# A change to a kernel

A Trainium2 kernel in Tile. Each change is traced through the code before it is run; then its result is given, and at the end why.

## The inputs

From the reference program:

~~~python
D_MODEL = 1024
BATCH = 1
SEQ = 1024
DEPTH = 1
D_MIX = D_MODEL
D_A = D_MIX // 2
D_B = D_MIX - D_A
HEAD_DIM = 64
N_GROUPS_A = D_A // HEAD_DIM
N_GROUPS_B = D_B // HEAD_DIM
K_SHORT = 3
K_CONFORMER = 31
K_FFN = 3
D_FF = 2816
D_IN = 3 * D_A + 2 * D_B
RMS_EPS = 1e-6
LN_EPS = 1e-5
DEPTH_2 = 2
N_A = DEPTH_2 // 2
N_B = DEPTH_2 - N_A
EXPAND = 2
A_WIDTH = EXPAND * D_MODEL
POOL_WINDOWS = (2, 4, 8, 16)
N_POOL_GROUPS = len(POOL_WINDOWS)
GROUP_WIDTH = A_WIDTH // N_POOL_GROUPS
N_HEADS = D_MODEL // HEAD_DIM
N_KV_HEADS = max(1, N_HEADS // 8)
GQA_GROUPS = N_HEADS // N_KV_HEADS
B_WIDTH = N_HEADS * HEAD_DIM
WINDOW = 128
BLOCK = 128
N_BUCKETS = 32
MAX_DISTANCE = 128
EPS = 1e-6
NEG_INF = -1e30
_drawn_inputs = setup_inputs
def setup_inputs(seed=0):
    out = dict(first_inputs(seed))
    for name, value in second_inputs(seed + 1).items():
        if name != "x":
            out[name + "_2"] = value
    return out
def setup_inputs(seed=0):
    import zlib
    import numpy as np
    out = dict(_drawn_inputs(seed))
    spreads = {}
    factors = {'conv_b_b': 4.085,
     'ln_b_b': 7.492,
     'norm_g_2': 4.152,
     'ada_b_2': 3.799,
     'a_scale_2': 3.038,
     'kv_norm_g_2': 8.0,
     'kv_ada_b_2': 8.0,
     'b_sinks_2': 64.0,
     'rel_bias_2': 3.25}
    for name, (base, spread) in spreads.items():
        noise = np.random.default_rng([zlib.crc32(name.encode()), seed]).standard_normal(out[name].shape)
        drawn = base * np.exp(spread * noise) if base else spread * noise
        out[name] = __import__('jax').numpy.asarray(drawn.astype(out[name].dtype))
    for name, factor in factors.items():
        out[name] = (out[name] * factor).astype(out[name].dtype)
    return out
~~~

## The kernel

This version passes the check below. Parts that the changes do not touch are left out, as marked.

~~~python
import math
from collections import deque
from contextlib import ExitStack
import numpy as np
import concourse.bass as bass
import concourse.tile as tile
from concourse import mybir
from concourse._compat import with_exitstack
F32 = mybir.dt.float32
F32R = mybir.dt.float32r
ACTF = mybir.ActivationFunctionType
ALU = mybir.AluOpType
T = 1024
D = 1024
NK = 8
CH = 512
NC = 2
D_FF = 2816
NF = D_FF // 128
EPS = 1e-6
LN_EPS = 1e-5
WINDOWS = (2, 4, 8, 16)
# ... lines 23 to 32 stand in the diff
    ("norm_mix_g", 8), ("conv_a_w", 12), ("conv_b_w", 124), ("conv_b_b", 4), ("ln_b_g", 4),
    ("ln_b_b", 4), ("norm_ffn_g", 8), ("conv_ffn_w", 3 * NF), ("norm_final_g", 8), ("c_2", 8),
    ("norm_g_2", 16), ("ada_b_2", 48), ("a_scale_2", 16), ("kv_norm_g_2", 8), ("kv_ada_b_2", 16),
    ("final_g_2", 8),
)
VEC_OFF = {}
NVEC = 0
for _n, _w in VEC_FIELDS:
    VEC_OFF[_n] = NVEC
    NVEC += _w
@with_exitstack
def kernel_body(ctx: ExitStack, tc: tile.TileContext, a: dict, out: bass.AP):
    nc = tc.nc
    PE, ACT, DVE, POOL = nc.tensor, nc.scalar, nc.vector, nc.gpsimd
    NS = 92
    const = ctx.enter_context(tc.tile_pool(name="const", bufs=1))
    slots = ctx.enter_context(tc.tile_pool(name="slots", bufs=NS))
    psum_ctx = ExitStack()
    banks = {"p": psum_ctx.enter_context(tc.tile_pool(name="psa", bufs=6, space=bass.MemoryType.PSUM))}
    conv_ps = psum_ctx.enter_context(tc.tile_pool(name="psc", bufs=1, space=bass.MemoryType.PSUM))
    dram = ctx.enter_context(tc.tile_pool(name="dram", bufs=1, space=bass.MemoryType.DRAM))
    small = ctx.enter_context(tc.tile_pool(name="small", bufs=6))
    wide_ctx = ExitStack()
    wide = wide_ctx.enter_context(tc.tile_pool(name="wide", bufs=8))
    late = {}
    def S(name="s", dtype=F32):
        return slots.tile([128, CH], dtype, tag="S", name=name)
    def L(name="l", dtype=F32):
        return wide.tile([128, 1060], dtype, tag="L", name=name)
    def P(name="p"):
        return banks["p"].tile([128, CH], F32, tag="P", name=name)
    def r32(t):
        return t.bitcast(F32)
    ctx.enter_context(tc.manual_schedule())
# ... lines 67 to 70 left out
    neghalf = const.tile([128, 8], F32, name="neghalf")
    modv = const.tile([128, 64], F32, name="modv")
    gain = const.tile([128, 24], F32, name="gain")
    cact = const.tile([128, 8], F32, name="cact")
    rcnt = const.tile([128, 16], F32, name="rcnt")
    kvb = const.tile([128, 2], F32, name="kvb")
    sink4 = const.tile([128, N_HEADS], F32, name="sink4")
    def V(name, i):
        o = VEC_OFF[name] + i
        return vec[:, o:o + 1]
    seq = []
    def col(name, e):
        seq.append((name, e))
    gate, val, cg, hh_, bg_ = 16, 12, 8, 0, 4
    for part, j in ((gate, 0), (val, 0), (gate, 1), (val, 1), (cg, 0), (hh_, 0), (bg_, 0), (gate, 2), (val, 2),
                    (cg, 1), (hh_, 1), (bg_, 1), (gate, 3), (val, 3), (cg, 2), (hh_, 2), (cg, 3), (hh_, 3),
                    (bg_, 2), (bg_, 3)):
# ... lines 88 to 102 stand in the diff
        col("a_w_in_2", 16 + 4 * g)
        if g > 0:
            col("a_w_out_2", 4 * g - 2)
            col("a_w_out_2", 4 * g - 1)
        col("a_w_in_2", 16 + 4 * g + 1)
        col("a_w_group_2", 2 * g)
        col("a_w_in_2", 16 + 4 * g + 2)
        if g < 3:
            col("a_w_out_2", 4 * g)
            col("a_w_out_2", 4 * g + 1)
        col("a_w_in_2", 16 + 4 * g + 3)
        col("a_w_group_2", 2 * g + 1)
    for i in range(12, 16):
        col("a_w_out_2", i)
    col("w_kv_2", 0)
    col("w_kv_2", 1)
    qz = [("q", 0), ("q", 1), ("z", 0), ("q", 2), ("z", 1), ("q", 3), ("z", 2), ("q", 4), ("z", 3),
          ("q", 5), ("z", 4), ("q", 6), ("z", 5), ("q", 7), ("z", 6), ("z", 7)]
    for kind, j in qz:
        col("b_w_in_2", j + (8 if kind == "z" else 0))
    for i in range(8):
        col("b_w_out_2", i)
    raw, wts = {}, {}
    st = {"dma": 0, "split": 0, "pos": 0}
    on_split = {}
    def w_dma_half(i, h):
        name, u = seq[i]
        t = S("raw")
        nc.sync.dma_start(out=t, in_=a[name][u, :, h * CH:(h + 1) * CH])
        raw.setdefault(i, []).append(t)
    def w_dma(i):
        for h in range(2):
            w_dma_half(i, h)
    def w_split_half(i, h, on_dve=False):
        t = raw[i][h]
        hi, lo = S("whi", F32R), S("wlo", F32R)
        (DVE.tensor_copy if on_dve else ACT.copy)(hi, t)
        (DVE if on_dve else POOL).tensor_tensor(lo, t, r32(hi), ALU.subtract)
        hs, ls = wts.setdefault(i, ([], []))
# ... lines 142 to 147 stand in the diff
            w_split_half(i, h, on_dve)
        del raw[i]
    def ahead(dma_to, split_to):
        while st["dma"] < min(dma_to, len(seq)):
            w_dma(st["dma"])
            st["dma"] += 1
        while st["split"] < min(split_to, len(seq)):
# ... lines 155 to 166 stand in the diff
            begin += [at] * n
        else:
            n = skewed.get((name, u), 1)
# ... lines 170 to 176 stand in the diff
        for what, ptr, f in (("dma", "dma", w_dma), ("split", "split", w_split)):
            while st[ptr] < len(seq) and begin[st[ptr]] < clock["now"] + clock[what]:
                f(st[ptr])
                st[ptr] += 1
    def need(name, u):
        i = st["pos"]
        assert seq[i] == (name, u), (seq[i], name, u)
        st["pos"] += 1
# ... lines 185 to 190 stand in the diff
        for g in list(chains):
            try:
                next(g)
            except StopIteration:
                chains.remove(g)
        back(nbg)
    def back(n):
        for _ in range(min(n, len(bg))):
            bg.popleft()()
    def launch(g):
        next(g)
        chains.append(g)
        return g
    def finish(g):
        if g in chains:
            for _ in g:
                pass
            chains.remove(g)
    def mm_col(ps, W, H, c):
        hs, ls = W
        n = 0
        for k in range(NK):
            if k == 4:
                pump()
            sl = slice((k % 4) * 128, (k % 4) * 128 + 128)
            for wt, hh in ((hs, H[0]), (hs, H[1]), (ls, H[0])):
                PE.matmul(ps, lhsT=wt[k // 4][:, sl], rhs=hh[k, c], start=(n == 0), stop=(n == 23))
                n += 1
        tick(24)
    def mm_row(ps, Ws, acts, d, c):
        n, last = 0, 3 * len(Ws) - 1
        sl = slice((d % 4) * 128, (d % 4) * 128 + 128)
        for (hs, ls), (ah, al) in zip(Ws, acts):
            for wt, hh in ((hs, ah), (hs, al), (ls, ah)):
                PE.matmul(ps, lhsT=wt[d // 4][:, sl], rhs=hh[c], start=(n == 0), stop=(n == last))
                n += 1
        tick(last + 1)
    def mm_rows_late(Ws, acts, ds, c, evac):
        pss = [P() for _ in ds]
        for part, f in ((slice(0, -1), True), (slice(-1, None), False)):
            for d, ps in zip(ds, pss):
                n, last = 0, 3 * len(Ws[part]) - 1
                sl = slice((d % 4) * 128, (d % 4) * 128 + 128)
                for (hs, ls), (ah, al) in zip(Ws[part], acts[part]):
                    for wt, hh in ((hs, ah), (hs, al), (ls, ah)):
                        PE.matmul(ps, lhsT=wt[d // 4][:, sl], rhs=hh[c], start=(f and n == 0),
                                  stop=(not f and n == last))
                        n += 1
                tick(last + 1)
                if f:
                    pump(2)
                else:
                    evac(d, c, ps)
    def block_sums(acc, n, y=None):
        t = L("tr") if n > CH else S("tr")
        if y is None:
            y = small.tile([128, 32], F32, tag="bsum", name="bsum", bufs=3)[:, 0:n // 32]
        DVE.transpose(t[:, 0:n], acc[:, 0:n])
        DVE.tensor_reduce(y, t[:, 0:n].rearrange("p (b j) -> p b j", j=32), mybir.AxisListType.X, ALU.add)
        return y
    def quad_sums(y):
        ps = P("sums")
        n = y.shape[1]
        PE.matmul(ps[:, 0:n], lhsT=quad, rhs=y, start=True, stop=True)
        return ps
    def tok_sums(y, scale, eps=None, groups=1):
        ps = quad_sums(y)
        outs = []
        w = y.shape[1] // groups
        for g in range(groups):
            r = small.tile([128, 4], F32, tag="r", name="r")[:, 0:w // 4]
            for n in range(4):
                q = slice(32 * n, 32 * n + 32)
                src = ps[q, g * w + n:(g + 1) * w:4]
# ... lines 265 to 271 left out
    def diag(r):
        w = r.shape[1]
        rh = small.tile([128, 4], F32R, tag="rh", name="rh", bufs=3)[:, 0:w]
        rl = small.tile([128, 4], F32, tag="rl", name="rl", bufs=3)[:, 0:w]
        DVE.tensor_copy(rh, r)
        DVE.tensor_tensor(rl, r, r32(rh), ALU.subtract)
        d = S("dh", F32R)[:, 0:w * 128], S("dl", F32R)[:, 0:w * 128]
        for b in range(w):
            DVE.tensor_scalar(d[0][:, b * 128:(b + 1) * 128], ident, r32(rh)[:, b:b + 1], None, ALU.mult)
            ACT.activation(d[1][:, b * 128:(b + 1) * 128], ident, ACTF.Copy, scale=rl[:, b:b + 1])
        return d
    def spread(d):
        ps = P("spread")[:, 0:d[0].shape[1]]
        PE.matmul(ps, lhsT=ones, rhs=d[0], start=True, stop=False)
        PE.matmul(ps, lhsT=ones, rhs=d[1], start=False, stop=True)
        return ps
# ... lines 288 to 292 left out
    def inv_rms(y, n, eps):
        return power(tok_sums(y, 1.0 / n, eps)[0])
    later = deque()
    def sq_into(acc, x, first, scale=None, eng=None):
# ... lines 297 to 308 left out
    def split_scaled(x, g):
        hi, lo = S("hhi", F32R), S("hlo", F32R)
        ACT.activation(hi, x, ACTF.Copy, scale=g)
        later.append(lambda: DVE.scalar_tensor_tensor(lo, x, g, r32(hi), ALU.mult, ALU.subtract))
        return hi, lo
    def split(x, lo_eng=None):
        hi, lo = S("ahi", F32R), S("alo", F32R)
        ACT.copy(hi, x)
        (lo_eng or POOL).tensor_tensor(lo, x, r32(hi), ALU.subtract)
        return hi, lo
    R = {}
    def rms_chain(acc, c, key, w0, wd, w1):
        y = block_sums(acc, CH)
        for _ in range(w0):
            yield
        r = inv_rms(y, D, EPS)
        for _ in range(wd):
            yield
        d = diag(r)
        for _ in range(w1):
            yield
        ps = spread(d)
        t = S("R")
        ACT.copy(t, ps)
        R[key, c] = t
# ... lines 334 to 336 left out
    H = ({}, {})
# ... lines 338 to 361 left out
    acc = S("ss")
# ... lines 363 to 374 left out
        H[0][k, 1], H[1][k, 1] = split_scaled(xin[k, 1], V("norm_mix_g", k))
# ... lines 376 to 397 left out
    def start_conv_b(j):
# ... lines 399 to 403 left out
        def tap(k, lo, hi):
            if k == 1 and lo == 0:
                h["ps"] = conv_ps.tile([128, T], F32, tag="cps", name="cps")
            src = acc_t[j] if k == 1 else h["ps"]
            dst = acc_t[j] if k == 30 else h["ps"]
# ... lines 409 to 434 left out
    def evac_h(j, c, ps):
# ... lines 436 to 442 left out
        if c == 1:
            x = prod.pop(j)
            for cc in range(NC):
                y = S("ca")
                ACT.activation(y, x[:, cc * CH:(cc + 1) * CH], ACTF.Copy, scale=V("conv_a_w", j))
                for k in (1, 2):
                    t = S("cat")
                    ACT.activation(t, x[:, cc * CH + k:(cc + 1) * CH + k], ACTF.Copy,
                                   scale=V("conv_a_w", k * 4 + j))
# ... lines 452 to 454 left out
    def conv3(x, w):
        y = L("c3")
        ACT.activation(y[:, 0:T], x[:, 0:T], ACTF.Copy, scale=w(0))
        DVE.scalar_tensor_tensor(y[:, 0:T], x[:, 1:1 + T], w(1), y[:, 0:T], ALU.mult, ALU.add)
        DVE.scalar_tensor_tensor(y[:, 0:T], x[:, 2:2 + T], w(2), y[:, 0:T], ALU.mult, ALU.add)
        return y
    ACTS_H, ACTS_L = {}, {}
    def put_act(key, c, hl):
        ACTS_H.setdefault(key, [None, None])[c] = hl[0]
        ACTS_L.setdefault(key, [None, None])[c] = hl[1]
    def get_acts(keys):
        return [(ACTS_H[k], ACTS_L[k]) for k in keys]
    def drop_acts(keys):
        for k in keys:
            del ACTS_H[k], ACTS_L[k]
# ... lines 470 to 476 left out
        ps = P()
# ... lines 478 to 484 left out
    def ln_chain(c, w):
# ... lines 486 to 491 left out
        for _ in range(w[0]):
            yield
        d = diag(tok_sums(y, 1.0 / 512)[0])
        for _ in range(w[1]):
            yield
        ps = spread(d)
# ... lines 498 to 505 left out
        for _ in range(w[2]):
            yield
        r = inv_rms(y, 512, LN_EPS)
        for _ in range(w[3]):
            yield
        d = diag(r)
        for _ in range(w[4]):
            yield
        ps = spread(d)
        for j in range(4):
            t = acc_t[j][:, cs]
            DVE.scalar_tensor_tensor(t, t, V("ln_b_g", j), ps, ALU.mult, ALU.mult)
            ACT.activation(t, t, ACTF.Silu, bias=V("ln_b_b", j))
            put_act(("y", 4 + j), c, split(t))
    ln = {}
    def start_ln(c):
        ln[c] = launch(ln_chain(c, WAIT[f"ln{c}"]))
    NB_A = 4
    first = [(e, need("w_in", e)) for e in queue_in[:2]]
    late_ev = [do_in(e, W, 0, 0) for e, W in first]
    acc1 = S("ss")
    ACT.activation(acc1, xin.pop((0, 1)), ACTF.Square)
    sqs = []
    for k in range(1, NK):
        sqs.append(S("sq"))
        ACT.activation(sqs[-1], xin.pop((k, 1)), ACTF.Square)
    for f in lows[:3]:
        f()
    first.append((queue_in[2], need("w_in", queue_in[2])))
    late_ev.append(do_in(first[2][0], first[2][1], 0, 0))
    for f in lows[3:]:
        f()
    for t in sqs[5:]:
        POOL.tensor_tensor(sqs[4], sqs[4], t, ALU.add)
    for t in sqs[:5]:
        DVE.tensor_tensor(acc1, acc1, t, ALU.add)
    del sqs
    ch1 = launch(rms_chain(acc1, 1, "mix", *WAIT["mix1"]))
    for n, (e, W) in enumerate(first):
        late_ev.append(do_in(e, W, 1, 0))
        if n == 0:
            finish(ch)
            for f in late_ev[:3]:
                f and f()
    finish(ch1)
    for f in late_ev[3:]:
        f and f()
    del first
    X = {}
    for e in queue_in[3:]:
        W = need("w_in", e)
        for c in range(NC):
            do_in(e, W, c, NB_A)
    del H
    def load_x2(c):
        for k in range(NK):
            t = S("x")
            nc.sync.dma_start(out=t, in_=a["xT"][k * 128:(k + 1) * 128, c * CH:(c + 1) * CH])
            X[k, c] = t
    load_x2(0)
    load_x2(1)
    Ws = [need("w_out", i) for i in range(4)]
    acts = get_acts([("y", j) for j in range(4)])
    def evac_ya(d, c, ps):
        t = S("yo")
        ACT.copy(t, ps)
        POOL.tensor_tensor(X[d, c], X[d, c], t, ALU.add)
    mm_rows_late(Ws, acts, range(4), 0, evac_ya)
    for c, d in [(0, d) for d in range(4, NK)] + [(1, d) for d in range(NK)]:
        ps = P()
        mm_row(ps, Ws, acts, d, c)
        pump()
        evac_ya(d, c, ps)
        back(3)
# ... lines 580 to 589 stand in the diff
            ps = P()
            mm_row(ps, Ws, acts, d, c)
            pump()
# ... lines 593 to 602 stand in the diff
    sections = ([("ada", 0, s) for s in range(3)] + [("kv", 0, s) for s in range(2)]
                + [("ada", 1, s) for s in range(3)])
# ... lines 605 to 610 stand in the diff
            nc.sync.dma_start(out=t[:, 0:D], in_=src[k * 128:(k + 1) * 128, s * D:(s + 1) * D])
            h[k] = t
# ... lines 613 to 624 stand in the diff
            for n in range(4):
                q = slice(32 * n, 32 * n + 32)
# ... lines 627 to 639 stand in the diff
    def ada_all():
        for i in range(8):
            yield from ada_section(i)
        for o, sc, g in ((0, 1, VEC_OFF["norm_g_2"]), (8, 6, VEC_OFF["norm_g_2"] + 8),
                         (16, 4, VEC_OFF["kv_norm_g_2"])):
            DVE.scalar_tensor_tensor(gain[:, o:o + 8], modv[:, sc * 8:sc * 8 + 8], 1.0, vec[:, g:g + 8],
                                     ALU.add, ALU.mult)
# ... lines 647 to 672 stand in the diff
        for d in range(NK):
            for c in range(NC):
                ps = P()
                mm_row(ps, Ws, acts, d, c)
                if c == 1:
# ... lines 678 to 685 stand in the diff
        relb = small.tile([32, 16], F32, tag="relb", name="relb", bufs=1)
        nc.sync.dma_start(out=oneh[0:32, 0:384], in_=a["onehot"])
        nc.sync.dma_start(out=relb, in_=a["rel_bias_2"])
        nc.sync.dma_start(out=bmask[0:16, 0:384], in_=a["bandmask"])
        nc.sync.dma_start(out=sink4, in_=a["b_sinks_2"].to_broadcast([128, N_HEADS]))
        bias_io["t"] = (oneh, bmask, relb)
    def bias_rows():
        oneh, bmask, relb = bias_io.pop("t")
        ps = P("bias")
        PE.matmul(ps[0:16, 0:384], lhsT=relb, rhs=oneh[0:32, 0:384], start=True, stop=True)
        bdiag = S("bdiag")
        DVE.scalar_tensor_tensor(bdiag[0:16, 0:384], ps[0:16, 0:384], -1.0, bmask[0:16, 0:384],
# ... lines 698 to 743 stand in the diff
        Ws = [need(name, u) for u in units]
        acts = get_acts([(key, u) for u in units])
        for c in range(NC):
            for d in range(NK):
                ps = P()
                mm_row(ps, Ws, acts, d, c)
                pump()
                evac(d, c, ps)
            flush()
            after(c)
        drop_acts([(key, u) for u in units])
    ssa, ssb = {}, {}
    H = ({}, {})
    def evac_last_ffn(d, c, ps):
        x = X[d, c]
        DVE.tensor_tensor(x, ps, x, ALU.add)
# ... lines 760 to 763 left out
        sq_into(ssb[c], x, d == 0, V("norm_final_g", d), POOL)
    def make_h(c, ps, goff, shoff, on_pool, pause):
        def low(k, u, hi):
            lo = S("hlo", F32R)
            DVE.scalar_tensor_tensor(lo, u, modv[:, shoff + k:shoff + k + 1], r32(hi), ALU.add, ALU.subtract)
            H[0][k, c], H[1][k, c] = hi, lo
        prev = None
        for k in range(NK):
            u = S("hu")
            DVE.scalar_tensor_tensor(u, X[k, c], gain[:, goff + k:goff + k + 1], ps, ALU.mult, ALU.mult)
# ... lines 774 to 777 left out
            if k in on_pool:
                ACT.activation(u, u, ACTF.Identity, bias=sh)
                H[0][k, c], H[1][k, c] = split(u)
            else:
                hi = S("hhi", F32R)
                ACT.activation(hi, u, ACTF.Identity, bias=sh)
                prev = (k, u, hi)
            if k in pause:
                yield
        if prev:
            low(*prev)
    def chain_pool(c, w0, wd, w1):
        y = small.tile([128, 32], F32, tag="bsum", name="bsum", bufs=3)
        block_sums(ssa[c], CH, y[:, 0:16])
        block_sums(ssb[c], CH, y[:, 16:32])
        for _ in range(w0):
            yield
        m, r = tok_sums(y, 1.0 / D, EPS, 2)
        DVE.scalar_tensor_tensor(r, m, EPS, r, ALU.mult, ALU.add)
        r2 = power(r)
        r1 = power(m)
        for _ in range(wd):
            yield
        d2 = diag(r2)
        d1 = diag(r1)
        for _ in range(w1):
            yield
        yield from make_h(c, spread(d2), 0, MOD_SH0, *SPREAD[f"pool{c}"])
        yield
        r1b = S("R1")
        ACT.copy(r1b, spread(d1))
        for k in range(NK):
            def upd(k=k):
# ... lines 811 to 817 stand in the diff
    def evac_u(e, c, ps):
        if c == 0:
            t = L("up")
            POOL.memset(t[:, 0:16], 0.0)
            up_t[e] = t
        t = up_t[e]
        ACT.copy(t[:, 16 + c * CH:16 + (c + 1) * CH], ps)
        if c == 1:
            pool_p(e)
    PP_H, PP_L = {}, {}
    def pool_p(e):
        w = WINDOWS[e // 4]
        u = up_t.pop(e)
        s, m = u, 1
        while m < w:
            n = L("ps")
            if 2 * m < w:
                POOL.memset(n[:, 0:16], 0.0)
            DVE.tensor_tensor(n[:, 16:16 + T], s[:, 16:16 + T], s[:, 16 - m:16 - m + T], ALU.add)
            s, m = n, 2 * m
        f = small.tile([128, 16], F32, tag="fix", name="fix")
        DVE.tensor_tensor(f[:, 0:w - 1], s[:, 16:16 + w - 1], rcnt[:, 0:w - 1], ALU.mult)
        DVE.tensor_tensor(f[:, 0:w - 1], f[:, 0:w - 1], u[:, 16:16 + w - 1], ALU.subtract)
        DVE.scalar_tensor_tensor(s[:, 16:16 + T], s[:, 16:16 + T], 1.0 / w, u[:, 16:16 + T],
                                 ALU.mult, ALU.subtract)
        DVE.tensor_copy(s[:, 16:16 + w - 1], f[:, 0:w - 1])
        for c in range(NC):
            hi, lo = split(s[:, 16 + c * CH:16 + (c + 1) * CH])
            PP_H[e % 4, c], PP_L[e % 4, c] = hi, lo
    def evac_z(i, c, ps):
        t = S("sz")
        ACT.activation(t, ps, ACTF.Silu)
        sz[i, c] = t
    def do_z(i):
        W = need("a_w_in_2", 16 + i)
        for c in range(NC):
            ps = P()
            mm_col(ps, W, H, c)
            pump(2)
            evac_z(i, c, ps)
    def do_gm(g, hh):
        hs, ls = need("a_w_group_2", 2 * g + hh)
        for jj in range(2):
            i = 4 * g + 2 * hh + jj
            for c in range(NC):
                ps = P()
                n = 0
                for k in range(4):
                    o = (k % 2) * 256 + jj * 128
                    for wt, hx in ((hs, PP_H), (hs, PP_L), (ls, PP_H)):
                        PE.matmul(ps, lhsT=wt[k // 2][:, o:o + 128], rhs=hx[k, c],
                                  start=(n == 0), stop=(n == 11))
                        n += 1
                tick(12)
                pump(1)
                t = sz.pop((i, c))
                DVE.scalar_tensor_tensor(t, ps, V("a_scale_2", i), t, ALU.mult, ALU.mult)
                put_act(("m", i), c, split(t))
    def gated_x(d, c, ps, goff):
        DVE.scalar_tensor_tensor(X[d, c], ps, modv[:, goff + d:goff + d + 1], X[d, c], ALU.mult, ALU.add)
    nc.sync.dma_start(out=rcnt, in_=a["rcnt"])
    for g in range(4):
        if g == 0:
            Wu = [need("a_w_in_2", e) for e in range(4)]
            for e in range(4):
                ps = P()
                mm_col(ps, Wu[e], H, 0)
                pump()
                evac_u(e, 0, ps)
            finish(pend[1])
            for e in range(4):
                ps = P()
# ... lines 890 to 893 left out
        else:
            for e in range(4 * g, 4 * g + 4):
                W = need("a_w_in_2", e)
# ... lines 897 to 916 left out
    kvp = ctx.enter_context(tc.tile_pool(name="kvp", bufs=4))
    qp = ctx.enter_context(tc.tile_pool(name="qp", bufs=8))
    iK = seq.index(("w_kv_2", 0))
    def kv_shift(n):
        def chain(ts):
            acc = S("kvb")[:, 0:128]
# ... lines 923 to 942 left out
    H = ({}, {})
# ... lines 944 to 953 left out
        for _ in range(w0):
            yield
        r = inv_rms(y, D, EPS)
        for _ in range(wd):
            yield
        d = diag(r)
        for _ in range(w1):
            yield
        ps = spread(d)
# ... lines 963 to 976 left out
        ACT.activation(t, t, ACTF.Identity, bias=kvb[:, 0:1])
# ... lines 978 to 980 left out
        ACT.activation(t, t, ACTF.Identity, bias=kvb[:, 1:2])
        return t
    def v_tok(c, t):
        ps = P("vT")
# ... lines 985 to 993 left out
    KD = {}
    def dup_k(kv):
        f = S("kd0"), S("kd1")
        hi = kvp.tile([128, T], F32R, tag="khi", name="khi", bufs=2)
        lo = kvp.tile([128, T], F32R, tag="klo", name="klo", bufs=2)
# ... lines 999 to 1038 left out
    def load_bias(j):
        t = S("bias")
        src = bass.AP(brep.tensor, brep.offset + 2 * j * 128 * 384 + 127,
# ... lines 1042 to 1045 left out
    def pe_s(j, pg):
        hi, lo = KD[j // 4]
        out = []
        for b in (2 * pg, 2 * pg + 1):
# ... lines 1050 to 1053 left out
            for hd in range(2):
                q = QT[j, b // 4][hd][:, (b % 4) * 128:(b % 4) * 128 + 128]
                dst = ps[:, hd * 256 + o:hd * 256 + 256]
# ... lines 1057 to 1063 left out
        for bb, (ps, o) in enumerate(scores):
# ... lines 1065 to 1110 left out
    def his(j, tr):
        for b, ps, cs in tr:
            hi, lo = S("pth", F32R), S("ptl", F32R)
            ACT.copy(hi[:, cs], ps[:, cs])
            pts[j, b] = (hi, lo)
    def los(j, tr):
        for b, ps, cs in tr:
            hi, lo = pts[j, b]
            DVE.tensor_tensor(lo[:, cs], ps[:, cs], r32(hi[:, cs]), ALU.subtract)
    def pe_v(j, pg):
        ps = P("o")
        for bb in range(2):
            b = 2 * pg + bb
            kbs = (1,) if b == 0 else (0, 1)
            n, last = 0, 2 * len(kbs) - 1
# ... lines 1126 to 1168 left out
    todo = deque((j, pg) for j in range(8) for pg in range(4))
# ... lines 1170 to 1193 left out
        return any(x is not None for x in (s, n, t, v))
# ... lines 1195 to 1202 left out
        ps = P()
# ... lines 1204 to 1234 left out
    Ws = [need("b_w_out_2", i) for i in range(4)]
    acts = get_acts([("o", i) for i in range(4)])
# ... lines 1237 to 1255 left out
    Ws = [need("b_w_out_2", i) for i in (4, 5, 6, 7)]
    acts = get_acts([("o", i) for i in (4, 5, 6, 7)])
    def chain_final(i, acc, w0, wd, w1):
        c, lo, hi = parts[i]
# ... lines 1260 to 1288 left out
        for k in range(0, NK, n):
            def scale(k=k):
# ... lines 1291 to 1298 left out
                dst = out[k * 128:(k + n) * 128, c * CH + lo:c * CH + hi]
# ... lines 1300 to 1302 left out
    for i, (c, lo, hi) in enumerate(parts):
        acc = S("ssa")[:, 0:hi - lo]
        for d in range(NK):
            ps = P()[:, 0:hi - lo]
            n, sl = 0, slice((d % 4) * 128, (d % 4) * 128 + 128)
# ... lines 1308 to 1380 left out
~~~

## The check

Each version is built for the chip and then run in the instruction-level simulator with its race detector on. The run must end, and the outputs must be finite and agree with the reference within bounds. A version can fail by a data race, a semaphore race, a deadlock, NaN or inf, wrong values, a read of memory that it has not written, or a refusal by the build. The simulator fills memory that was never written with NaN and refuses most reads of bytes that still belong to an earlier tile. Tile gives a tile its slot at its first write; tiles of one tag take their slots in the order in which the code first writes them, while other ready work may be reordered; a deadlock over slots is found when the kernel is built.

## Change 1, to the kernel above

~~~diff
--- before.py
+++ after.py
@@ -23,10 +23,14 @@
 N_HEADS = 16
 BIG = 1e30
 WAIT = {"mix0": (5, 1, 1), "mix1": (4, 0, 2), "ln0": (4, 3, 5, 1, 3), "ln1": (5, 2, 3, 1, 2),
-        "ffn0": (3, 1, 2), "ffn1": (2, 0, 2), "pool0": (2, 0, 1), "pool1": (4, 0, 2),
+        "ffn0": (2, 1, 1), "ffn1": (2, 1, 1), "pool0": (2, 0, 1), "pool1": (4, 0, 2),
         "attn0": (2, 1, 1), "attn1": (4, 0, 3), "final0": (3, 2, 1), "final1": (3, 2, 1), "final2": (1, 0, 0)}
 SPREAD = {"pool0": ((1, 4, 7), (1, 3, 5)), "pool1": ((1, 3, 5, 7), ()), "attn0": ((1, 4, 7), (1, 3, 5)),
           "attn1": ((1, 3, 5, 7), ())}
+PREP_AHEAD = 4
+FFN_DMA = 120
+SUB_DVE = (2, 4)
+ADA_GAP = 2
 FINAL_DVE = ((1, 4, 7), (1, 3, 5, 7), (0, 1, 2, 4, 5, 6))
 BACC_KW = {"dynamic_dma_scratch_size": 1024}
 VEC_FIELDS = (
@@ -88,15 +92,29 @@
         col("w_in", part + j)
     for i in range(8):
         col("w_out", i)
-    for f in range(NF):
-        col("w_gate", f)
-        col("w_up", f)
-        if f % 2 == 0 and 2 <= f <= 18:
-            col("w_down", f - 2)
-            col("w_down", f - 1)
-    order_tail = seq[-1]
-    for f in range(18, 22):
-        col("w_down", f)
+    blocks = [[("w_gate", 0), ("w_gate", 2)], [("w_up", 0), ("w_gate", 4)]]
+    blocks += [[("w_up", f), ("w_gate", f + 4)] for f in range(2, NF - 4, 2)]
+    blocks.append([("w_up", NF - 4), ("w_up", NF - 2)])
+    PRELUDE = 2
+    first_use = {}
+    pairs = [g for b in blocks for g in b]
+    lead = pairs[:2 * PRELUDE]
+    for n, (name, f) in enumerate(lead):
+        first_use[name, f] = 12 * (n if n < 2 else n + 2)
+    body = 24 * len(lead)
+    for n, b in enumerate(blocks):
+        at0 = body + 120 * n if n < PRELUDE else body + 120 * PRELUDE + 168 * (n - PRELUDE)
+        for m, (name, f) in enumerate(b):
+            if n >= PRELUDE:
+                first_use[name, f] = at0 + 12 * m
+            first_use[name, f + 1] = at0 + 12 * m + (0 if n < PRELUDE else 24)
+    FFN_MM = body + 120 * PRELUDE + 168 * (len(blocks) - PRELUDE)
+    for name, f in sorted(first_use, key=lambda k: first_use[k]):
+        col(name, f)
+    DOWN = ((0, 1), (2, 3, 4, 5), (6, 7, 8, 9), (10, 11, 12, 13), (14, 15, 16, 17), (18, 19, 20, 21))
+    for us in DOWN:
+        for f in us:
+            col("w_down", f)
     for g in range(4):
         for e in range(4):
             col("a_w_in_2", 4 * g + e)
@@ -142,6 +160,8 @@
         hs.append(hi)
         ls.append(lo)
     def w_split(i, on_dve=False):
+        if seq[i] in first_use:
+            return
         if i in on_split:
             on_split[i](raw[i])
         for h in range(2):
@@ -155,12 +175,17 @@
             w_split(st["split"])
             st["split"] += 1
     begin = []
-    skewed = {("w_in", 16): 3, ("w_gate", 0): 2, ("a_w_in_2", 0): 4, ("w_kv_2", 0): 2, ("b_w_in_2", 0): 3}
+    skewed = {("w_in", 16): 3, ("a_w_in_2", 0): 4, ("w_kv_2", 0): 2, ("b_w_in_2", 0): 3}
     rows = ("w_out", "w_down", "a_w_out_2", "b_w_out_2")
     at = 0
     while len(begin) < len(seq):
         name, u = seq[len(begin)]
         n = 1
+        if (name, u) in first_use:
+            begin.append(at + first_use[name, u])
+            if seq[len(begin)] not in first_use:
+                at += FFN_MM
+            continue
         if name in rows:
             while n < 4 and len(begin) + n < len(seq) and seq[len(begin) + n] == (name, u + n):
                 n += 1
@@ -170,7 +195,7 @@
             begin += [at + 24 * m for m in range(n)]
         at += 48 * n
     for i in reversed(range(len(seq) - 1)):
-        begin[i] = min(begin[i], begin[i + 1] - 28)
+        begin[i] = min(begin[i], begin[i + 1] - (12 if seq[i] in first_use else 28))
     clock = {"now": 0, "dma": 240, "split": 110}
     def tick(n=0):
         clock["now"] += n
@@ -185,6 +210,11 @@
         ahead(i + 1, i + 1)
         tick()
         return wts.pop(i)
+    def need_raw(name, u):
+        i = seq.index((name, u))
+        st["pos"] = max(st["pos"], i + 1)
+        ahead(i + 1, 0)
+        return raw.pop(i)
     chains = []
     bg = deque()
     def pump(nbg=0):
@@ -580,10 +610,74 @@
     drop_acts([("y", j) for j in range(4)])
     Ws = [need("w_out", 4 + i) for i in range(4)]
     acts = get_acts([("y", 4 + j) for j in range(4)])
-    H = ({}, {})
+    xf = dram.tile([D, T], F32, name="xf")
+    ff = dram.tile([D_FF, T], F32, name="ff")
+    def rows_of(t, k, c):
+        return t[k * 128:(k + 1) * 128, c * CH:(c + 1) * CH]
+    HB = {n: [None] * 4 for n in ("11", "21", "22", "t1", "t2", "t3", "t4")}
+    hf = {}
+    def part(name, i, x, on_pool):
+        hi, lo = S("hhi", F32R), S("hlo", F32R)
+        ACT.copy(hi, x)
+        (POOL if on_pool else DVE).tensor_tensor(lo, x, r32(hi), ALU.subtract)
+        HB[name][i] = (hi, lo)
+    def blocks_of_h(c, get):
+        if c == 0:
+            for k in range(NK):
+                hf[k] = get(k)
+                part("11" if k < 4 else "21", k % 4, hf[k], k % 2)
+                if k % 2:
+                    yield
+            return
+        h1, h2, t1, t2 = [], [], [], []
+        for i in range(4):
+            h1.append(get(i))
+            h2.append(get(i + 4))
+            t1.append(S("t1"))
+            DVE.tensor_tensor(t1[i], h1[i], hf[i], ALU.subtract)
+            t2.append(S("t2"))
+            DVE.tensor_tensor(t2[i], h2[i], t1[i], ALU.subtract)
+            part("t2", i, t2[i], i % 2)
+            if i % 2:
+                yield
+        for i in range(4):
+            t = S("t3")
+            DVE.tensor_tensor(t, h2[i], h1[i], ALU.subtract)
+            part("t3", i, t, i % 2)
+        yield
+        for i in range(4):
+            part("t1", i, t1[i], i % 2)
+        yield
+        for i in range(4):
+            t = S("t4")
+            DVE.tensor_tensor(t, hf[i + 4], t2[i], ALU.subtract)
+            part("t4", i, t, i % 2)
+        yield
+        for i in range(4):
+            part("22", i, h2[i], i % 2)
+        hf.clear()
+    def chain_ffn(acc, c, w0, wd, w1):
+        y = block_sums(acc, CH)
+        for _ in range(w0):
+            yield
+        r = inv_rms(y, D, EPS)
+        for _ in range(wd):
+            yield
+        d = diag(r)
+        for _ in range(w1):
+            yield
+        ps = spread(d)
+        def get(k):
+            h = S("h")
+            DVE.scalar_tensor_tensor(h, X[k, c], V("norm_ffn_g", k), ps, ALU.mult, ALU.mult)
+            return h
+        yield from blocks_of_h(c, get)
+    while bg:
+        bg.popleft()()
+    finish(ln[0])
+    psum_ctx.close()
+    banks["p"] = ctx.enter_context(tc.tile_pool(name="psb", bufs=8, space=bass.MemoryType.PSUM))
     for c in range(NC):
-        while bg:
-            bg.popleft()()
         finish(ln[c])
         acc = S("ss")
         for d in range(NK):
@@ -593,10 +687,10 @@
             x = X[d, c]
             DVE.tensor_tensor(x, ps, x, ALU.add)
             flush()
-            H[0][d, c], H[1][d, c] = split_scaled(x, V("norm_ffn_g", d))
             sq_into(acc, x, d == 0)
+            nc.sync.dma_start(out=rows_of(xf, d, c), in_=x)
         flush()
-        launch(rms_chain(acc, c, "ffn", *WAIT[f"ffn{c}"]))
+        launch(chain_ffn(acc, c, *WAIT[f"ffn{c}"]))
     drop_acts([("y", 4 + j) for j in range(4)])
     del Ws
     ACT.activation(cact, vec[:, VEC_OFF["c_2"]:VEC_OFF["c_2"] + 8], ACTF.Silu)
@@ -605,6 +699,7 @@
     def ada_section(i):
         kind, l, s = sections[i]
         h = {}
+        halves = (slice(0, CH), slice(CH, D))
         def one(k):
             t = L("adaw")
             src = a["ada_w_2"][l] if kind == "ada" else a["kv_ada_w_2"]
@@ -613,12 +708,16 @@
         def mac(k):
             t = h.pop(k)
             if k == 0:
-                h["acc"] = L("adaacc")
-                DVE.tensor_scalar(h["acc"][:, 0:D], t[:, 0:D], cact[:, 0:1], None, ALU.mult)
-            else:
-                y = h["acc"]
-                DVE.scalar_tensor_tensor(y[:, 0:D], t[:, 0:D], cact[:, k:k + 1], y[:, 0:D],
-                                         ALU.mult, ALU.add)
+                h["acc"] = P("ada"), P("ada")
+            for n, hs in enumerate(halves):
+                src = h["acc"][n]
+                if k == 0:
+                    DVE.tensor_scalar(src, t[:, hs], cact[:, 0:1], None, ALU.mult)
+                    continue
+                dst = src
+                if k == 7:
+                    dst = h["sum", n] = S("adas")
+                DVE.scalar_tensor_tensor(dst, t[:, hs], cact[:, k:k + 1], src, ALU.mult, ALU.add)
         def fin():
             b = VEC_OFF["ada_b_2"] + l * 24 + s * 8 if kind == "ada" else VEC_OFF["kv_ada_b_2"] + s * 8
             ps = quad_sums(h["y"])
@@ -627,13 +726,17 @@
                 DVE.tensor_tensor(modv[q, i * 8:(i + 1) * 8], ps[q, n:32:4], vec[q, b:b + 8], ALU.add)
         yield
         one(0)
+        yield
         for k in range(8):
             if k < 7:
                 one(k + 1)
-            yield
+            for _ in range(ADA_GAP):
+                yield
             mac(k)
         yield
-        h["y"] = block_sums(h["acc"], D)
+        h["y"] = small.tile([128, 32], F32, tag="bsum", name="bsum", bufs=3)
+        for n in range(2):
+            block_sums(h["sum", n], CH, h["y"][:, 16 * n:16 * n + 16])
         yield
         yield
         fin()
@@ -647,26 +750,136 @@
         f = VEC_OFF["norm_final_g"]
         DVE.tensor_tensor(gain[:, 0:8], gain[:, 0:8], vec[:, f:f + 8], ALU.mult)
     MOD_SH0, MOD_GT0, MOD_KSH, MOD_SH1, MOD_GT1 = 0, 16, 24, 40, 56
-    g_t, sR = {}, {}
-    def evac_fgate(f, c, ps):
-        if c == 0:
-            t = L("g")
+    PROD = {1: ("11", "a", True), 6: ("t2", "b", True), 2: ("21", "a", False), 7: ("t3", "b", False),
+            5: ("t1", "f", True), 4: ("t4", "b", False), 3: ("22", "f", False)}
+    small_op = {"n": 0}
+    class Pair:
+        def __init__(self, name, f, raws, put):
+            self.name, self.f, self.put, self.raws = name, f, put, raws
+            self.raw, self.w, self.bank = {}, {}, {}
+        def half(self, u, h):
+            if u not in self.raw:
+                self.raw[u] = need_raw(self.name, self.f + u)
+            return self.raw[u][h]
+        def keep(self, x):
+            hi, lo = S("whi", F32R), S("wlo", F32R)
+            ACT.copy(hi, x)
+            small_op["n"] += 1
+            eng = DVE if small_op["n"] % 7 in SUB_DVE else POOL
+            eng.tensor_tensor(lo, x, r32(hi), ALU.subtract)
+            return hi, lo
+        def added(self, x, y, op):
+            t = S("ws")
+            DVE.tensor_tensor(t, x, y, op)
+            return t
+        def prep(self, p):
+            if p == 1:
+                t = self.half(0, 0)
+            elif p == 2:
+                t = self.half(0, 1)
+            elif p == 4:
+                t = self.half(1, 1)
+            elif p == 6:
+                self.s1 = self.added(self.half(1, 0), self.half(1, 1), ALU.add)
+                t = self.s2 = self.added(self.s1, self.half(0, 0), ALU.subtract)
+            elif p == 7:
+                t = self.added(self.half(0, 0), self.half(1, 0), ALU.subtract)
+            elif p == 5:
+                t = self.s1
+            else:
+                t = self.added(self.half(0, 1), self.s2, ALU.subtract)
+            self.w[p] = self.keep(t)
+        def product(self, p):
+            name, bank, begins = PROD[p]
+            if begins:
+                self.bank[bank] = P()
+            ps, (hi, lo) = self.bank[bank], self.w.pop(p)
+            n = 0
+            for i, (bh, bl) in enumerate(HB[name]):
+                sl = slice(i * 128, (i + 1) * 128)
+                for wt, hh in ((hi, bh), (hi, bl), (lo, bh)):
+                    PE.matmul(ps, lhsT=wt[:, sl], rhs=hh, start=(begins and n == 0), stop=(n == 11),
+                              skip_group_check=True)
+                    n += 1
+            tick(12)
+        def evac(self, p):
+            a_, b_, f_ = (self.bank.get(n) for n in "abf")
+            if p == 1:
+                self.p1 = S("p1")
+                ACT.copy(self.p1, a_)
+            elif p == 6:
+                self.q = S("q")
+                DVE.tensor_tensor(self.q, b_, self.p1, ALU.add)
+            elif p == 7:
+                self.u3 = S("u3")
+                DVE.tensor_tensor(self.u3, b_, self.p1, ALU.add)
+            elif p == 2:
+                self.put(self.f, 0, a_, None)
+            elif p == 4:
+                self.put(self.f + 1, 0, b_, self.p1)
+            elif p == 5:
+                self.put(self.f + 1, 1, f_, self.u3)
+            else:
+                self.put(self.f, 1, f_, self.q)
+    g_t, sf, up_raw = {}, {}, {}
+    stores = deque()
+    def conv_gate(f):
+        g = g_t.pop(f)
+        y = L("c3")
+        w = lambda k: V("conv_ffn_w", k * NF + f)
+        bg.append(lambda: ACT.activation(y[:, 0:T], g[:, 0:T], ACTF.Copy, scale=w(0)))
+        for k in (1, 2):
+            bg.append(lambda k=k: DVE.scalar_tensor_tensor(y[:, 0:T], g[:, k:k + T], w(k), y[:, 0:T],
+                                                           ALU.mult, ALU.add))
+        def last():
+            ACT.activation(y[:, 0:T], y[:, 0:T], ACTF.Silu)
+            sf[f] = y
+            for c in range(NC):
+                if (f, c) in up_raw:
+                    times_up(f, c, up_raw.pop((f, c)))
+        bg.append(last)
+    gate_n = {}
+    def put_gate(f, c, ps, more):
+        if f not in g_t:
+            t = g_t[f] = L("g")
             POOL.memset(t[:, 0:1], 0.0)
             POOL.memset(t[:, 1025:1026], 0.0)
-            g_t[f] = t
-        t = g_t[f]
-        DVE.tensor_tensor(t[:, 1 + c * CH:1 + (c + 1) * CH], ps, R["ffn", c], ALU.mult)
-        if c == 1:
-            y = conv3(g_t.pop(f), lambda k: V("conv_ffn_w", k * NF + f))
-            ACT.activation(y[:, 0:T], y[:, 0:T], ACTF.Silu)
-            for cc in range(NC):
-                t = S("sR")
-                POOL.tensor_tensor(t, y[:, cc * CH:(cc + 1) * CH], R["ffn", cc], ALU.mult)
-                sR[f, cc] = t
-    def evac_fup(f, c, ps):
-        t = sR.pop((f, c))
-        DVE.tensor_tensor(t, ps, t, ALU.mult)
-        put_act(("f", f), c, split(t))
+            gate_n[f] = 0
+        o = g_t[f][:, 1 + c * CH:1 + (c + 1) * CH]
+        if more is None:
+            ACT.copy(o, ps)
+        else:
+            DVE.tensor_tensor(o, ps, more, ALU.add)
+        gate_n[f] += 1
+        if gate_n[f] == 2:
+            conv_gate(f)
+    up_n = {}
+    def up_done(f, c, t):
+        stores.append(lambda: nc.sync.dma_start(out=rows_of(ff, f, c), in_=t))
+        up_n[f] = up_n.get(f, 0) + 1
+        if up_n[f] == 2:
+            del sf[f]
+    def times_up(f, c, t):
+        s_ = sf[f][:, c * CH:(c + 1) * CH]
+        small_op["up"] = small_op.get("up", 0) + 1
+        (DVE if small_op["up"] % 3 == 0 else POOL).tensor_tensor(t, t, s_, ALU.mult)
+        up_done(f, c, t)
+    def put_up(f, c, ps, more):
+        t = S("f")
+        if more is None:
+            if f in sf:
+                DVE.tensor_tensor(t, ps, sf[f][:, c * CH:(c + 1) * CH], ALU.mult)
+                up_done(f, c, t)
+                return
+            ACT.copy(t, ps)
+        else:
+            DVE.tensor_tensor(t, ps, more, ALU.add)
+        if f in sf:
+            bg.append(lambda: times_up(f, c, t))
+        else:
+            up_raw[f, c] = t
+    def add_x(d, c, ps):
+        DVE.tensor_tensor(X[d, c], ps, X[d, c], ALU.add)
     def down(name, units, key, evac):
         Ws = [need(name, u) for u in units]
         acts = get_acts([(key, u) for u in units])
@@ -678,8 +891,6 @@
                     pump()
                 evac(d, c, ps)
         drop_acts([(key, u) for u in units])
-    def add_x(d, c, ps):
-        DVE.tensor_tensor(X[d, c], ps, X[d, c], ALU.add)
     bias_io = {}
     def bias_load():
         oneh, bmask = S("oneh"), S("bmask")
@@ -698,46 +909,75 @@
                                  ALU.mult, ALU.add)
         nc.sync.dma_start(out=brep, in_=bdiag[0:16, 0:384].unsqueeze(1).to_broadcast([16, 128, 384]))
     brep = dram.tile([16, 128, 384], F32, name="brep")
-    psum_ctx.close()
-    banks["p"] = ctx.enter_context(tc.tile_pool(name="psb", bufs=8, space=bass.MemoryType.PSUM))
-    for f in range(NF):
-        Wg, Wu = need("w_gate", f), need("w_up", f)
-        if f == 0:
-            pg = [P(), P()]
-            pu = [P(), P()]
-            mm_col(pg[0], Wg, H, 0)
-            mm_col(pu[0], Wu, H, 0)
-            pump()
-            mm_col(pg[1], Wg, H, 1)
-            pump()
-            mm_col(pu[1], Wu, H, 1)
-            pump()
-            while chains:
-                pump()
-            for c in range(NC):
-                evac_fgate(0, c, pg[c])
-            for c in range(NC):
-                evac_fup(0, c, pu[c])
+    group = {}
+    for b in blocks:
+        for name, f in b:
+            group[name, f] = Pair(name, f, None, put_gate if name == "w_gate" else put_up)
+    lead = [group[g] for g in pairs[:2 * PRELUDE]]
+    steps = [(g, p) for n in range(0, len(lead), 2) for p in (1, 2) for g in lead[n:n + 2]]
+    for n, b in enumerate(blocks):
+        for p in (1, 6, 2, 7, 5, 4, 3):
+            if n < PRELUDE and p in (1, 2):
+                continue
+            steps += [(group[g], p) for g in b]
+    dma_ahead = clock["dma"]
+    clock["dma"] = FFN_DMA
+    ready = 0
+    for n, (g, p) in enumerate(steps):
+        while ready < min(n + PREP_AHEAD + 1, len(steps)):
+            steps[ready][0].prep(steps[ready][1])
+            ready += 1
+        while len(stores) > 1:
+            stores.popleft()()
+        g.product(p)
+        pump(2 if len(bg) > 6 else 1)
+        g.evac(p)
+        if n == 48:
             chains.append(ada_all())
-        else:
+        if n == 80:
+            bias_load()
+        if n == 90:
+            bias_rows()
+    clock["dma"] = dma_ahead
+    def ff_load(units):
+        tiles = {}
+        def load(u, c):
+            t = tiles[u, c] = S("fl")
+            nc.sync.dma_start(out=t, in_=rows_of(ff, u, c))
+        def cut(u, c):
+            put_act(("f", u), c, split(tiles.pop((u, c))))
+        todo = [lambda u=u, c=c: load(u, c) for u in units for c in range(NC)]
+        return todo, [lambda u=u, c=c: cut(u, c) for u in units for c in range(NC)]
+    while bg:
+        bg.popleft()()
+    while stores:
+        stores.popleft()()
+    for c in range(NC):
+        for k in range(NK):
+            X[k, c] = S("x")
+            nc.sync.dma_start(out=X[k, c], in_=rows_of(xf, k, c))
+    for todo in ff_load(DOWN[0]):
+        for f in todo:
+            f()
+    def down_ffn(n):
+        units = DOWN[n]
+        todo = [f for part_ in ff_load(DOWN[n + 1]) for f in part_]
+        Ws = [need("w_down", u) for u in units]
+        acts = get_acts([("f", u) for u in units])
+        for d in range(NK):
             for c in range(NC):
                 ps = P()
-                mm_col(ps, Wg, H, c)
+                mm_row(ps, Ws, acts, d, c)
                 pump()
-                evac_fgate(f, c, ps)
-            for c in range(NC):
-                ps = P()
-                mm_col(ps, Wu, H, c)
-                pump()
-                evac_fup(f, c, ps)
-        del Wg, Wu
-        if f == 2:
-            bias_load()
-        if f == 3:
-            bias_rows()
-        if f % 2 == 0 and 2 <= f <= 18:
-            down("w_down", (f - 2, f - 1), "f", add_x)
-    del H
+                for f in todo[:1]:
+                    f()
+                del todo[:1]
+                add_x(d, c, ps)
+        for f in todo:
+            f()
+        drop_acts([("f", u) for u in units])
+    for n in range(len(DOWN) - 1):
+        down_ffn(n)
     while chains:
         pump()
     def chunk_out(name, units, key, evac, after):
@@ -811,7 +1051,7 @@
                 DVE.scalar_tensor_tensor(X[k, c], X[k, c], V("norm_final_g", k), r1b, ALU.mult, ALU.mult)
             bg.append(upd)
     pend = []
-    chunk_out("w_down", (18, 19, 20, 21), "f", evac_last_ffn,
+    chunk_out("w_down", DOWN[-1], "f", evac_last_ffn,
               lambda c: pend.append(launch(chain_pool(c, *WAIT[f"pool{c}"]))))
     finish(pend[0])
     up_t, sz = {}, {}
~~~

### Trace

1. Hunks in order.
 - `WAIT`: ffn waits become (2,1,1). New constants `PREP_AHEAD`, `FFN_DMA`, `SUB_DVE`, `ADA_GAP`.
 - Column order of `w_gate`/`w_up` is sorted by `first_use`; all 22 `w_down` units follow.
 - `w_split` returns early for those columns; `begin` and its spacing change; `need_raw` is added.
 - New DRAM tiles `xf`, `ff`; `HB` (tag S), `chain_ffn`; `psum_ctx.close()` moves earlier.
 - `ada_section` accumulates in two P banks, then S tiles.
 - `Pair` replaces the gate/up products with seven products. `put_gate`, `put_up`, `stores`, `bg` handle the outputs.
 - X is reloaded from `xf` ahead of `down_ffn`, which loads the next activations; the last chunk uses `DOWN[-1]`.

2. Does `seq` cover every column? Blocks: 1 + 1 + 8 (f = 2..16) + 1 = 11. Gates 0,2 / 4 / 6..20 and ups 0 / 2..16 / 18,20 appear once each, and f+1 is added beside each, giving 44 columns. `need_raw` sets `st["pos"] = max(...)`, so after the last column `need("w_down", 0)` finds its position. `ahead(i + 1, 0)` loads earlier entries in order. The split pointer crosses these entries by the early return, leaving `raw` intact for `raw.pop(i)`.

3. Is the algebra right? With A = weight halves (u,h) and B = `11`, `21`, h1 (12), h2 (22): s1=A21+A22, s2=s1-A11, s3=A11-A21, s4=A12-s2; t1=B12-B11, t2=B22-t1, t3=B22-B12, t4=B21-t2. Output (f,0) is P1+P2. Output (f+1,0) is P6+P7+P4+P1, with +P4 right because t4 is negated. Output (f+1,1) is P5+(P6+P7+P1), and (f,1) is P5+P3+(P6+P1). `PROD` and `evac` give exactly these, the Winograd form.

4. PSUM flags: bank b is started by p 6, read by the `q` evac, then continued by 7 and 4 with `start=False`. The Trainium skill's PSUM page keeps bits set until the next first matmul in that bank and quadrant, and allows a synchronised mid-group read. Each P tile has its own bank and Tile orders read against write, so accumulation is intact. Banks a and f work likewise.

5. Can `HB` still hold None when a product unpacks it? `chain_ffn(0)` has 2+1+1+4 = 8 yields. The launch plus the eight pumps of the c=1 rows finish it, so `11` and `21` are full at step 0. `chain_ffn(1)` has 4+2+1+1+1 = 9 yields. The launch reaches 1, and pumps of steps 0..4 reach 6, where `t2` is full. The lead is 8 steps of p 1 and p 2 only. By step 8, the first p 6, `t3`, `t1` and `t4` are full too; the pump of step 8 fills `22`, needed much later by p 3. No None is met.

6. PSUM count: a lives s0..s4, b s2..s10, f s8..s12 for the first pair, one step later for the second, at most 4 banks. `ada` adds 2, sums or spread 1, bias 1: 8 of 8 at the very worst. The early close follows `finish(ln[0])` and an emptied `bg`; `P()` reads `banks["p"]` anew, so `ln[1]` continues in psb. Whether its unprinted lines 498 to 505 keep a bank over a yield cannot be seen; the printed structure uses `ps` before the next waits.

7. S slots, 92: does program order ever need more? HB fills 7*4*2 = 56.
 - Middle block at s7: raws 2 own + 8 next = 10, prepared weights 10, `s2` 2, p1/q/u3 6: 84. One or two `f` tiles and three ada tiles bring 89.
 - Prelude step 8: 56 + 12 raws + 10 + 4 `p1` + about 5 = 87. Step 6 during the chain: about 85.
 - Before the last block: 56 + 8 raws + 10 + 4 sums + 1 q + w_down 6 = 85, then up and store tiles 3 and ada 3 = 91. HB `11` is freed after s1, before the splits of `w_down` 2 and 3.
 - Bias at n 90 (s6): 82 + 2 + 3 + ada 3 = 90.
 This is narrow but fits, provided a tile is freed by its last access and not by the Python object held in `Pair`. The spill of X to `xf`, with X still naming the old tiles, relies on the same rule.

8. L slots, 8: at s9..s11 `sf` for f..f+3, `g` for f+4 and f+5, two `adaw`: 8. The c3 tile of f+5 is first written at s12. The last use of `sf[f+1]` is the p 4 multiply, queued at s10 and run by the pump of s11. So a slot is free. The c3 of f+4 comes after the queued p 3 multiply, which frees `sf[f]`. `g` for the next gate starts at s5, after the conv taps drained at s4. No cycle.

9. Operands and late names: `mac` reads one SBUF and one PSUM tensor and writes fp32 PSUM, legal on VectorE. GpSimd in `keep`, `part`, `times_up` touches SBUF only, since `put_up` first evacuates by ACT or DVE. `brep` is defined before `bias_rows` runs. Lambdas capture call parameters or `k=k`. If `f` is not yet in `sf`, `up_raw` holds the tile and `last()` consumes it.

10. DRAM traffic: `xf` gets all 16 blocks before `X[k, c] = S("x")`; every `ff` row block is stored, as `while stores` flushes before `ff_load`. Both are tiles, so Tile orders store and load on semaphores.

11. Down phase: `down_ffn(0)` takes 2 units, then four groups of 4, then `DOWN[-1]`. Each `todo` for four units has 8 loads then 8 cuts over 16 iterations. At iteration 14: X 16, acts 16, next 13, W 8, lookahead 24: 77, plus ada. It fits.

12. Weighing: no wrong value, missing writer or illegal operand was found. The riskiest new access is the continued accumulation in bank b after its read, closed by `start=(begins and n == 0)`. The remaining risk is the slot budget near 91 of 92, which would show as a build deadlock. The forecast is a pass.

Verdict before the run: it passes the check (chance of passing: 75 in 100).

### Result

The version passed the check. It also gave the right result on a Trainium2 chip.

## Why change 1 passed

A near version deadlocked:

~~~text
DeadlockException: Deadlock detected!
Tile g_3653 (needed by I-3654, InstMemset from kernel.py::845) is waiting for a slot of tag 'L' of pool 'wide' (bufs=8); all of that tag's slots are held by adaw_3601, adaw_3650, c3_3425, c3_3452, c3_3474, c3_3500, g_3078, g_3254.
If the tiles on a line above must be live at the same time, raise bufs= for their tag or give some of them another tag.
  line 1616, in kernel: with tile.TileContext(nc) as tc:
~~~

From that version to this one:

~~~diff
--- before.py
+++ after.py
@@ -933,9 +933,9 @@
         pump(2 if len(bg) > 6 else 1)
         g.evac(p)
-        if n == len(lead) * 2:
+        if n == 48:
             chains.append(ada_all())
-        if n == 60:
+        if n == 80:
             bias_load()
-        if n == 70:
+        if n == 90:
             bias_rows()
     clock["dma"] = dma_ahead
~~~

The narrowest place is tag `L`, eight slots, once `ada_all` keeps two `adaw` tiles live. In a middle block from step 48 on, with s0 its first step, `pump` has issued the last tap of the previous gates at s4, before `put_gate` writes a new `g` at s5. At s9 the count is four `c3`, two `g`, two `adaw`: 8 of 8. The `c3` written at s12 takes the slot freed by the multiply that s11 pumps.

The near version started `ada_all` at `len(lead) * 2`, which is 8, inside the prelude. There four convolutions enter `bg` at steps 14 to 17, 16 entries. `pump(2 if len(bg) > 6 else 1)` has not issued the second tap of gate 2 by step 23, where p 5 of the `("w_gate", 4)` pair first writes gate 5's `g`. Likely mapping, since the message gives ids only: four `c3` for gates 0 to 3, `g_3078` gate 2, `g_3254` gate 4, two `adaw`, and `g_3653` gate 5. What frees gate 2's tile is written later than the memset that waits.

`if n == 48:` keeps `adaw` out of that backlog. The rule comes from the message, the task's slot rule (a tag's tiles take slots in the order of first writes, with `bufs=8`) and `tc.manual_schedule()`, under which each engine issues its instructions in the order written, so what frees the slot cannot be moved ahead.

The trace in hindsight. The forecast was right. Step 8 decided it: its count of 8 at s9 to s11, the taps drained at s4 and the `c3` first written at s12 all recount correctly. It covers only middle blocks, and never sets the start step of `ada_all` against the prelude, where two `adaw` would make nine needed. Step 12: "The remaining risk is the slot budget near 91 of 92" is false; step 8's own 8 of 8 for `L` has no slot spare, and the near version stopped there. Steps 4 and 7 are settled by the pass: the continued bank b and the S budget hold. Step 6 rested on the left-out lines of `ln_chain`. The other counts recomputed (9 yields, 44 columns, 84, 77) agree.

To carry over. When a background chain that holds slots of a shared tag is started inside an unrolled schedule, count that tag at the chain's first steps too, including the backlog in the deferred queue, and not only in the steady block.
